# A change to a kernel

A Trainium2 kernel in Tile. Each change is traced through the code before it is run; then its result is given, and at the end why.

## The inputs

From the reference program:

~~~python
D_MODEL = 1024
BATCH = 1
SEQ = 1024
DEPTH = 1
GRID_W = 64
CTX_LEN = 256
N_BRANCH = 4
BRANCH_W = D_MODEL // 4
S5_GROUP = 16
S5_GROUPS = BRANCH_W // S5_GROUP
S5_STATE = 64
NA_HEAD_DIM = 64
NA_HEADS = BRANCH_W // NA_HEAD_DIM
NA_WIN_ROWS = 8
NA_WIN_COLS = 16
NA_SCALE = NA_HEAD_DIM ** -0.5
CONV_W = 3
CHUNK = 128
SGU_GROUPS = 4
SGU_GROUP_W = BRANCH_W // SGU_GROUPS
D_FF = 4 * D_MODEL
N_MOD = 6
EPS = 1e-6
NEG_INF = -1e30
N_SLOTS = 9
IN_W = N_SLOTS * BRANCH_W + N_BRANCH * D_MODEL
SPLIT_IDX = tuple(BRANCH_W * k for k in range(1, N_SLOTS + 1))
kernel_name = 'hybrid_diffusion_parallel_mixer'
_first_inputs = setup_inputs
_narrow_inputs = setup_inputs
~~~

The reference program's inputs, by name, type and shape:

~~~text
x: float32 [1, 1024, 1024]
c: float32 [1, 1024]
ctx: float32 [1, 256, 1024]
c_ctx: float32 [1024]
ada_w: float32 [1, 1024, 6144]
ada_b: float32 [1, 6144]
norm_g: float32 [1, 2, 1024]
final_g: float32 [1024]
w_in: float32 [1, 1024, 6400]
w_branch: float32 [1, 4, 256, 1024]
w_out: float32 [1, 1024, 1024]
s5_lam_re: float32 [1, 2, 16, 64]
s5_lam_im: float32 [1, 2, 16, 64]
s5_log_dt: float32 [1, 2, 16]
s5_b_re: float32 [1, 2, 16, 64, 16]
s5_b_im: float32 [1, 2, 16, 64, 16]
s5_c_re: float32 [1, 2, 16, 16, 64]
s5_c_im: float32 [1, 2, 16, 16, 64]
s5_d: float32 [1, 256]
s5_glu_w: float32 [1, 256, 256]
s5_glu_b: float32 [1, 256]
na_rpb: float32 [1, 4, 15, 31]
conv_w: float32 [1, 3, 256]
sgu_ln_g: float32 [1, 256]
sgu_ln_b: float32 [1, 256]
sgu_w: float32 [1, 4, 128, 128]
sgu_b: float32 [1, 4, 128]
w_ff1: float32 [1, 1024, 4096]
w_ff2: float32 [1, 4096, 1024]
~~~

## The kernel

This version passes the check below. Parts that the changes do not touch are left out, as marked.

~~~python
import math
from contextlib import ExitStack
import numpy as np
import concourse.bass as bass
import concourse.tile as tile
from concourse import mybir
from concourse.masks import make_identity
from concourse._compat import with_exitstack
F32 = mybir.dt.float32
F32R = mybir.dt.float32r
I32 = mybir.dt.int32
AF = mybir.ActivationFunctionType
# ... lines 13 to 17 left out
L = 1024
LC = 256
NK = 8
EPS = 1e-6
NEG = -1e30
MAGIC = 12582912.0
TWO_PI = 2.0 * math.pi
PI_LO = 3.1415925
def _parts(value, bits):
    out = []
    rest = value
    for b in bits:
        m, e = math.frexp(rest)
        p = math.ldexp(math.floor(m * (1 << b)), e - b)
        out.append(p)
        rest -= p
# ... lines 34 to 39 stand in the diff
LN2_PARTS = _parts(math.log(2.0), (11, 12))
@with_exitstack
def tile_backbone(ctx: ExitStack, tc: tile.TileContext, a: dict, out: bass.AP):
    nc = tc.nc
    V = nc.vector
    S = nc.scalar
    G = nc.gpsimd
    T = nc.tensor
    def pool(name, **kw):
        return tc.tile_pool(name=name, bufs=kw.pop("bufs", 1), **kw)
    def tt(o, x, y, op):
        V.tensor_tensor(out=o, in0=x, in1=y, op=op)
    def ts(o, x, s1, op0, s2=None, op1=None, eng=None):
        kw = {} if op1 is None else {"op1": op1}
        (eng or V).tensor_scalar(out=o, in0=x, scalar1=s1, scalar2=s2, op0=op0, **kw)
    def stt(o, x, s, y, op0, op1):
        V.scalar_tensor_tensor(out=o, in0=x, scalar=s, in1=y, op0=op0, op1=op1)
    def split(hi, lo, src):
        S.activation(hi, src, AF.Copy)
        tt(lo, src, hi.bitcast(F32), ALU.subtract)
    def mm3(acc, w, x, start, stop):
        T.matmul(acc, w[0], x[0], start=start, stop=False)
        T.matmul(acc, w[0], x[1], start=False, stop=False)
# ... lines 63 to 69 stand in the diff
    ones = const.tile([128, 128], F32, name="ones")
    V.memset(ones, 1.0)
    onec = ones[:, 0:1]
    sil = const.tile([128, NK, 2], F32, name="sil")
    ngt = const.tile([128, 2, NK], F32, name="ngt")
    fgt = const.tile([128, NK], F32, name="fgt")
    adab = const.tile([128, 6 * NK], F32, name="adab")
    mod0 = const.tile([128, 2, 2, NK], F32, name="mod0")
    modl = []
    for i in range(4):
        modl.append(const.tile([128, NK], F32, name=f"modl{i}"))
    ud = dram.tile([16, 16, 8, 160], F32, name="ud")
    yd = dram.tile([16, 16, 8, 128], F32, name="yd")
# ... lines 83 to 88 stand in the diff
        ts(y.bitcast(I32), y.bitcast(I32), -1, ALU.mult, 0x5F3759DF, ALU.add)
        yield
        for _ in range(3):
            tt(q, y, y, ALU.mult)
            yield
            stt(q, q, -0.5, v, ALU.mult, ALU.mult)
            yield
            stt(y, q, 1.5, y, ALU.add, ALU.mult)
            yield
    def rsqrt_table(y, v, q):
        V.reciprocal(y, v)
        S.activation(y, y, AF.Sqrt)
        tt(q, y, y, ALU.mult)
        stt(q, q, -0.5, v, ALU.mult, ALU.mult)
        stt(y, q, 1.5, y, ALU.add, ALU.mult)
    def rsqrt(y, v, q, beside=()):
        for _ in rsqrt_steps(y, v, q):
            next(beside, END) if beside else None
    def fexp(o, x, t1, t2, ti):
        ts(t1, x, 1.0 / math.log(2.0), ALU.mult, MAGIC, ALU.add)
        yield
        ts(t1, t1, -MAGIC, ALU.add)
        yield
        stt(t2, t1, -LN2_PARTS[0], x, ALU.mult, ALU.add)
        yield
        stt(t2, t1, -LN2_PARTS[1], t2, ALU.mult, ALU.add)
        yield
        stt(t2, t1, -LN2_PARTS[2], t2, ALU.mult, ALU.add)
        ts(t1, t1, -127.0, ALU.max, 127.0, ALU.min)
        yield
        ts(o, t2, 1.0 / 5040.0, ALU.mult, 1.0 / 720.0, ALU.add)
        ts(t1, t1, 127.0, ALU.add)
        yield
        V.tensor_copy(ti, t1)
        for n in (120.0, 24.0, 6.0, 2.0, 1.0, 1.0):
            tt(o, o, t2, ALU.mult)
            yield
            ts(o, o, 1.0 / n, ALU.add)
            if n == 120.0:
                ts(ti, ti, 23, ALU.logical_shift_left)
# ... lines 129 to 131 left out
    def together(*chains):
        chains = list(chains)
        while chains:
            chains = [c for c in chains if next(c, END) is not END]
    def load_chunk(src, dma=None):
        raw = wpool.tile([128, 1024], F32, tag="raw", name="raw")
        (dma or nc.sync).dma_start(raw, src)
        return raw
    def load_w(src, shape):
        raw = load_chunk(src)
        hi = wpool.tile([128, 1024], F32R, tag="whi", name="whi")
        lo = wpool.tile([128, 1024], F32R, tag="wlo", name="wlo")
        split(hi, lo, raw)
        pat = dict(k=shape)
        return (hi.rearrange("p (k c) -> p k c", **pat), lo.rearrange("p (k c) -> p k c", **pat))
    def w_in(chunk):
        return load_w(a["w_in"][chunk], 8)
    right = ExitStack()
    P_al = right.enter_context(pool("p_al", side="right"))
    P_y = right.enter_context(pool("p_y", bufs=2, side="right", reuse_waits="tile"))
    alh = P_al.tile([128, NK, L], F32R, name="alh")
    all_ = P_al.tile([128, NK, L], F32R, name="all")
    psS = ExitStack()
    pq = psS.enter_context(tc.tile_pool(name="psS", bufs=1, space=PSUM, reuse_waits="tile"))
# ... lines 156 to 159 left out
    def ps_mm():
        return pp.tile([128, 512], F32, tag="mm", name="mm")
    def ps_t():
        return pp.tile([128, 512], F32, tag="t", name="pt")
    def ps_s():
        return pp.tile([128, 1024], F32, tag="s", name="sc", bufs=1)
    P_r = ExitStack()
    acp = P_r.enter_context(pool("p_ac", side="right"))
    ach = acp.tile([128, NK, LC], F32R, name="ach")
    acl = acp.tile([128, NK, LC], F32R, name="acl")
    P_v = ExitStack()
    pv = P_v.enter_context(pool("p_v"))
    vtok = pv.tile([128, 10, 256], F32, name="vtok")
    kctx = [pv.tile([128, LC], F32R, name=f"kctx{h}") for h in range(4)]
# ... lines 174 to 194 stand in the diff
        q = st.tile([128, ntile], F32, name=f"{tagp}_q")
        ts(v, ss, 1.0 / D, ALU.mult, EPS, ALU.add)
        if table:
            rsqrt_table(y, v, q)
        else:
            rsqrt(y, v, q, beside)
        return y
    def diag(st, y, t, bufs=2):
        dg = st.tile([128, 128], F32, tag="dg", name="dg", bufs=bufs)
        ts(dg, ident, y[:, t : t + 1], ALU.mult)
        return dg
    def bcast_rows(st, y, n, ps):
        rb = ps()
        for t in range(n):
            T.matmul(rb[:, t * 128 : (t + 1) * 128], ones, diag(st, y, t), start=True, stop=True)
        return rb
    def s5_params(prm):
        names = "dt z0 z1 t1 t2 mg den cr ci a0 a1 b0 b1".split()
        q = {n: s5p.tile([128, 16], F32, name=f"s5_{n}") for n in names}
        ti = s5p.tile([128, 16], I32, name="s5_ti")
        yield from fexp(q["dt"], ld, q["t1"], q["t2"], ti)
# ... lines 216 to 219 left out
        def angle(i, t1, t2):
            ts(t1, q["z1"], 1.0 / TWO_PI, ALU.mult, 0.25 * i, ALU.add)
            yield
            ts(t1, t1, MAGIC, ALU.add)
            yield
            ts(t1, t1, -MAGIC, ALU.add)
            yield
            x = q["z1"]
            for p in PI_PARTS:
                stt(t2, t1, -p, x, ALU.mult, ALU.add)
                yield
                x = t2
            if i:
                ts(t2, t2, 0.5 * math.pi, ALU.add)
                yield
            ts(sc[:, i], t2, -PI_LO, ALU.max, PI_LO, ALU.min)
        def den():
# ... lines 237 to 241 left out
            V.reciprocal(q["den"], q["den"])
        r8 = s5p.tile([128, 16], F32, name="r8")
        def magnitude():
            yield from fexp(q["mg"], q["z0"], q["t1"], q["t2"], ti)
# ... lines 246 to 260 left out
        def powers():
# ... lines 262 to 266 left out
            for n in (1, 2, 4):
                br = pwr[:, n : n + 1].to_broadcast([128, n, 16]) if n > 1 else pwr[:, 1:2]
                bi = pwi[:, n : n + 1].to_broadcast([128, n, 16]) if n > 1 else pwi[:, 1:2]
                t0, t1 = ta[:, 0, :n], ta[:, 1, :n]
# ... lines 271 to 289 left out
        def phasors():
            steps = [(sc[:, 1], sc[:, 0])] + [(e1r[:, i], e1i[:, i]) for i in range(2)] + [(epr[:, i], epi[:, i]) for i in range(8)]
# ... lines 292 to 300 left out
        def scale():
            yield
            ts(q["dt"], pwr[:, 1], -1.0, ALU.add)
            tt(q["b0"], pwi[:, 1], li, ALU.mult)
            yield
            tt(q["cr"], q["dt"], lr, ALU.mult)
            tt(q["ci"], pwi[:, 1], lr, ALU.mult)
            yield
            tt(q["cr"], q["cr"], q["b0"], ALU.add)
            tt(q["dt"], q["dt"], li, ALU.mult)
            yield
            tt(q["cr"], q["cr"], q["den"], ALU.mult)
            tt(q["ci"], q["ci"], q["dt"], ALU.subtract)
            yield
            tt(q["ci"], q["ci"], q["den"], ALU.mult)
# ... lines 316 to 350 left out
    class Norm:
# ... lines 352 to 356 left out
        def square(self, k):
            sq = st.tile([128, 512], F32, tag="sqa" if k == 0 else "sq", name="sq", bufs=1 if k == 0 else 2)[:, : self.n]
            if self.eng is G:
                G.tensor_tensor(out=sq, in0=self.src(k), in1=self.src(k), op=ALU.mult)
            else:
                S.activation(sq, self.src(k), AF.Square)
            self.sqs.append(sq)
        def add(self, eng=None):
            (eng or self.eng).tensor_tensor(out=self.sqs[0], in0=self.sqs[0], in1=self.sqs.pop(1), op=ALU.add)
        def sums(self, ks=range(NK), eng=None):
# ... lines 367 to 370 left out
        def total(self):
            for i, v in enumerate(self.sqs):
                for t in range(self.ntile):
                    T.matmul(self.ss[:, t : t + 1], v[:, t * 128 : (t + 1) * 128], onec,
                             start=(i == 0 and t == 0), stop=(i == 1 and t == self.ntile - 1))
        def rstd(self, beside=()):
            self.y = finish_rstd(st, self.ss[:, : self.ntile], self.ntile, self.tagp, beside=beside)
        def diags(self):
            self.dgs = [diag(st, self.y, t, 4) for t in range(self.ntile)]
        def spread(self):
            self.rb = self.ps()[:, : self.n]
            for t, dg in enumerate(self.dgs):
                T.matmul(self.rb[:, t * 128 : (t + 1) * 128], ones, dg, start=True, stop=True)
# ... lines 384 to 386 left out
    def x_mod(nrm, c0, ks, between=None):
        def scale(k):
            stt(nrm.src(k), nrm.src(k), mod0[:, 0, 1, k : k + 1], nrm.rb, ALU.mult, ALU.mult)
        scale(ks[0])
        for i, k in enumerate(ks):
# ... lines 392 to 395 left out
            hi, lo = alh[:, k, c0 : c0 + 512], all_[:, k, c0 : c0 + 512]
# ... lines 397 to 399 left out
    def c_mod(ks):
        rb = n1.rb
        def scale(k):
            stt(xc(k), xc(k), mod0[:, 1, 1, k : k + 1], rb, ALU.mult, ALU.mult)
# ... lines 404 to 410 left out
    class ModGroup:
# ... lines 412 to 435 left out
        def flip(self):
# ... lines 437 to 439 left out
            ks = slice(2 * g, 2 * g + 2)
# ... lines 441 to 443 left out
    def proj(w, half, ps=ps_mm):
        acc = ps()
# ... lines 446 to 450 left out
        acc = ps_mm()
# ... lines 452 to 454 left out
    def k_stacks(acc, n, dst):
        for h in range(2):
            src = acc[64 * h : 64 * h + 64, :n]
            hi = dst(h)[64 * h : 64 * h + 64]
            lo = dst(h)[64 - 64 * h : 128 - 64 * h]
# ... lines 460 to 523 left out
        for nm, src in (("r", wr), ("i", wi)):
# ... lines 525 to 551 left out
        xs = []
# ... lines 553 to 579 left out
        V.tensor_tensor_scan(out=flat(xr), data0=flat(rt), data1=flat(pr_), initial=0.0, op0=ALU.mult, op1=ALU.add)
        V.tensor_tensor_scan(out=flat(xi), data0=flat(rt), data1=flat(pi_), initial=0.0, op0=ALU.mult, op1=ALU.add)
# ... lines 582 to 598 left out
        py = ps_t()
# ... lines 600 to 608 left out
    def token_major(slot, hi, lo):
        for b in range(2):
            raw = load_chunk(a["w_in"][2 * slot + b])
            cs = slice(b * 128, (b + 1) * 128)
            split(hi[:, :, cs], lo[:, :, cs], raw.rearrange("p (k c) -> p k c", k=8))
    def token_tiles(x, t0, n, hi, lo, emit, dst0):
        accs = [ps_mm() for _ in range(n // 2)]
        for k in range(NK):
            for t in range(n):
# ... lines 618 to 620 left out
                first, last = k == 0 and t % 2 == 0, k == NK - 1 and t % 2 == 1
# ... lines 622 to 624 left out
        for i, acc in enumerate(accs):
            emit(dst0 + 2 * i, acc)
    xl = (alh, all_)
# ... lines 628 to 636 left out
    def bank(tag):
# ... lines 638 to 643 left out
    def v_step(x, accs, t0, n, k):
        for t in range(n):
            o = accs[t // 2][:, (t % 2) * 256 : (t % 2) * 256 + 256]
            xs = slice((t0 + t) * 128, (t0 + t + 1) * 128)
            first, last = k == 0 and t % 2 == 0, k == NK - 1 and t % 2 == 1
# ... lines 649 to 653 left out
        xs = slice(512 * half, 512 * half + 512)
# ... lines 655 to 657 left out
    def split_w(raw, eng=G):
        hi = wpool.tile([128, 1024], F32R, tag="whi", name="whi")
        lo = wpool.tile([128, 1024], F32R, tag="wlo", name="wlo")
        S.activation(hi, raw, AF.Copy)
        eng.tensor_tensor(out=lo, in0=raw, in1=hi.bitcast(F32), op=ALU.subtract)
# ... lines 663 to 667 left out
        eng.tensor_tensor(out=vwl[:, :, cs], in0=raw.rearrange("p (k c) -> p k c", k=8), in1=vwh[:, :, cs].bitcast(F32), op=ALU.subtract)
    def warm(n):
        for _ in range(n):
            T.matmul(wb[:, :128], ones, ones, start=True, stop=True)
    def v(k):
        return lambda: v_step(xl, b_v, 4 * cur, 4, k)
# ... lines 674 to 695 left out
        for _ in range(7):
# ... lines 697 to 768 left out
        for _ in prm_steps:
# ... lines 770 to 783 left out
            kt = st.tile([128, LC], F32, tag="sq", name="kt", bufs=2)
# ... lines 785 to 789 left out
    pp = psA.enter_context(tc.tile_pool(name="psA", bufs=3, space=PSUM, reuse_waits="tile"))
    P_s5 = ExitStack()
    s5 = P_s5.enter_context(pool("p_s5", reuse_waits="tile"))
    P_r.close()
    P_cs = ExitStack()
    cs = P_cs.enter_context(pool("p_cs", side="right", reuse_waits="tile"))
    done = {}
    def sgu():
# ... lines 798 to 803 left out
        vs = cs.tile([128, 8, 256], F32, name="vs")
        st6 = cs.tile([128, 8, 6], F32, name="st6")
        mv = cs.tile([128, 8, 2], F32, name="mv")
        rs = cs.tile([128, 8], F32, name="sgrs")
# ... lines 808 to 817 left out
        for t0 in (0, 4):
# ... lines 819 to 880 left out
    def s5_tail(s5):
# ... lines 882 to 902 left out
        nxt = load_y(0, 0)
        yield
        yield
        for blk in range(2):
            for half in range(2):
                y, u = nxt
                if (blk, half) != (1, 1):
                    nxt = load_y(blk + half, 1 - half)
# ... lines 911 to 936 left out
    def attention(at):
# ... lines 938 to 942 left out
        for pair in range(2):
            ks = [at.tile([128, L], F32R, tag=f"ks{h}", name=f"ks{h}") for h in range(2)]
# ... lines 945 to 962 left out
            for half in range(2):
                acc = proj(w, half)
                xs = slice(half * 512, half * 512 + 512)
                for h in range(2):
                    src = acc[64 * h : 64 * h + 64, :]
                    for d in range(2):
                        ds = slice(64 * d, 64 * d + 64)
# ... lines 970 to 979 left out
            def scores(i):
# ... lines 981 to 985 left out
                for h in range(2):
# ... lines 987 to 1001 left out
                    V.tensor_tensor_reduce(
                        out=e[:, 256 : 256 + nb], in0=sc[:, 256 : 256 + nb],
                        in1=bt[h][:, bias0 : bias0 + nr].rearrange("p s c -> p (s c)"),
                        scale=1.0, scalar=m[:, 0:1], op0=ALU.add, op1=ALU.max, accum_out=m[:, 1:2])
# ... lines 1006 to 1048 left out
            for i in range(8):
                nxt = scores(i + 1) if i < 7 else None
# ... lines 1051 to 1056 left out
    def side():
# ... lines 1058 to 1061 left out
        with pool("p_st", reuse_waits="tile") as st5:
            yield from s5_tail(st5)
        with pool("p_att", reuse_waits="tile") as at:
            yield from attention(at)
        P_v.close()
    def wb_load(gp, br, dq):
        hi = gp.tile([128, 2, 256], F32R, tag=f"gwh{br % 2}", name=f"gwh{br}")
        lo = gp.tile([128, 2, 256], F32R, tag=f"gwl{br % 2}", name=f"gwl{br}")
        raw = wpool.tile([128, 1024], F32, tag="raw", name="raw")
# ... lines 1071 to 1074 left out
    def gates(gp, branches, first, last):
        wyc = {}
        late = None
        def merge(br, y, d, half, sg, pm, new, end):
            ds = slice(d % 2 * 128, d % 2 * 128 + 128)
# ... lines 1080 to 1093 left out
        for d in range(NK):
# ... lines 1095 to 1097 left out
            for bi, (br, y) in enumerate(branches):
                w = w_in(18 + 8 * br + d)
                for half in range(2):
# ... lines 1101 to 1107 left out
                    late = (br, y, d, half, sg, pm, first and bi == 0, bi == len(branches) - 1)
# ... lines 1109 to 1118 left out
    def mods(gp):
        def load(mi, qr, i):
            raw = gp.tile([128, 2, 256], F32, tag="mraw", name="mraw", bufs=2)
            G.dma_start(raw, a["ada2"][mi, i * 256 : (i + 1) * 256, qr * 256 : (qr + 1) * 256].rearrange("(k p) c -> p k c", p=128))
            return raw
        todo = [(mi, qr, i) for mi in range(4) for qr in range(4) for i in range(4)]
        nxt = load(*todo[0])
        for n, (mi, qr, i) in enumerate(todo):
            raw = nxt
            if n + 1 < len(todo):
                nxt = load(*todo[n + 1])
            if i == 0:
                macc = gp.tile([128, 256], F32, tag="macc", name="mlacc", bufs=1)
                ts(macc, raw[:, 0], sil[:, 0, 0:1], ALU.mult)
            else:
                stt(macc, raw[:, 0], sil[:, 2 * i, 0:1], macc, ALU.mult, ALU.add)
            stt(macc, raw[:, 1], sil[:, 2 * i + 1, 0:1], macc, ALU.mult, ALU.add)
            yield
            if i < 3:
                continue
            pc = ps_t()
            for q in range(2):
                T.matmul(pc[:, q : q + 1], macc[:, q * 128 : (q + 1) * 128], onec, start=True, stop=True)
            c0 = 2 * qr
            tt(modl[mi][:, c0 : c0 + 2], pc[:, :2], adab[:, 16 + 8 * mi + c0 : 18 + 8 * mi + c0], ALU.add)
            if mi == 2 and qr == 3:
                stt(modl[2], modl[2], 1.0, ngt[:, 1], ALU.add, ALU.mult)
    chain = side()
    def weave(main, *others):
        left = [0.0] * len(others)
        for _ in main:
            for i, (gen, rate) in enumerate(others):
                left[i] += rate
                while left[i] >= 1.0:
                    left[i] -= 1.0
                    next(gen, END)
    weave(conv(), (chain, R_CONV))
    weave(sgu(), (chain, R_CONV))
    P_cs.close()
    with pool("p_g1", side="right", reuse_waits="tile") as gp:
        mod_steps = mods(gp)
        weave(gates(gp, ((2, done["conv"]), (3, done["sgu"])), True, None), (chain, R_G1), (mod_steps, R_MODS))
        y0 = late_y(gp, 0)
        weave(gates(gp, ((0, y0),), False, None), (chain, R_G1), (mod_steps, R_MODS))
        for gen in (chain, mod_steps):
            for _ in gen:
                pass
    P_m = ExitStack()
    mp = P_m.enter_context(pool("p_m", reuse_waits="tile"))
    mh = mp.tile([128, NK, L], F32R, name="mh")
    ml = mp.tile([128, NK, L], F32R, name="ml")
    with pool("p_g2", side="right", reuse_waits="tile") as gp:
        y1 = late_y(gp, 1)
        for _ in gates(gp, ((1, y1),), False, (mh, ml)):
# ... lines 1173 to 1307 stand in the diff
    def cols(v, k):
        return c(f(v).reshape(k, 128).T)
    w_in = f(inp["w_in"])[0]
    rpb = f(inp["na_rpb"])[0]
    pad = np.zeros((4, 15, 127), np.float32)
    pad[:, :, 48:79] = rpb
    toep = np.stack([pad[:, :, 63 - q : 127 - q] for q in range(64)], axis=1)
    rpbt = np.concatenate([toep[:, :, 1:15], toep[:, :, 0:14]], axis=1).reshape(4, 128, 14, 64)
    amask = np.zeros((128, 64), np.float32)
    for q in range(64):
        s = min(max(q - 8, 0), 48)
        m = np.full(64, NEG, np.float32)
# ... lines 1320 to 1322 left out
    ada = f(inp["ada_w"])[0]
    def dp(v):
        return c(np.moveaxis(f(v)[0], 1, 2).reshape((128, 16) + f(v).shape[4:]))
    d = {
        "xT": c(f(inp["x"])[0].T),
        "ctxT": c(f(inp["ctx"])[0].T),
        "cc": c(np.stack([cols(f(inp["c"])[0], 8), cols(inp["c_ctx"], 8)], axis=-1)),
        "ada01": c(ada[:, :2048].reshape(8, 128, 2, 4, 2, 128).transpose(3, 1, 0, 2, 4, 5).reshape(4, 128, 8, 512)),
        "ada2": c(np.moveaxis(ada[:, 2048:].reshape(1024, 4, 1024), 1, 0)),
        "adab": cols(f(inp["ada_b"])[0], 48),
        "ng": c(np.stack([cols(f(inp["norm_g"])[0, i], 8) for i in range(2)], axis=1)),
        "fg": cols(inp["final_g"], 8),
        "w_in": c(w_in.reshape(8, 128, 50, 128).transpose(2, 1, 0, 3).reshape(50, 128, 1024)),
# ... lines 1336 to 1342 stand in the diff
        "s5br": c(f(inp["s5_b_re"])[0].transpose(0, 2, 1, 3).reshape(128, 16, 16)),
        "s5bi": c(f(inp["s5_b_im"])[0].transpose(0, 2, 1, 3).reshape(128, 16, 16)),
        "s5cr": c(f(inp["s5_c_re"])[0].transpose(0, 3, 1, 2).reshape(128, 16, 16)),
        "s5ci": c(f(inp["s5_c_im"])[0].transpose(0, 3, 1, 2).reshape(128, 16, 16)),
        "s5d": cols(f(inp["s5_d"])[0], 2),
        "gluw": c(f(inp["s5_glu_w"])[0].reshape(2, 128, 256).transpose(1, 0, 2)),
        "glub": cols(f(inp["s5_glu_b"])[0], 2),
        "rpbt": c(rpbt),
        "amask": amask,
        "cw": c(f(inp["conv_w"])[0].reshape(3, 2, 128).transpose(2, 1, 0)),
        "lng": c(np.broadcast_to(f(inp["sgu_ln_g"])[0], (128, 256))),
        "lnb": c(np.broadcast_to(f(inp["sgu_ln_b"])[0], (128, 256))),
        "sguw": c(f(inp["sgu_w"])[0].transpose(2, 0, 1)),
        "sgub": c(np.repeat(f(inp["sgu_b"])[0].reshape(2, 2, 128), 64, axis=1).transpose(1, 0, 2)),
    }
    return d
def kernel(**inputs):
# ... lines 1360 to 1366 left out
    out = nc.dram_tensor("out_0", (D, L), F32, kind="ExternalOutput").ap()
# ... lines 1368 to 1370 left out
    return np.ascontiguousarray(r.results[0]["out_0"].T)[None]
~~~

## The check

Each version is built for the chip and then run in the instruction-level simulator with its race detector on. The run must end, and the outputs must be finite and agree with the reference within bounds. A version can fail by a data race, a semaphore race, a deadlock, NaN or inf, wrong values, a read of memory that it has not written, or a refusal by the build. The simulator fills memory that was never written with NaN and refuses most reads of bytes that still belong to an earlier tile. Tile gives a tile its slot at its first write; tiles of one tag take their slots in the order in which the code first writes them, while other ready work may be reordered; a deadlock over slots is found when the kernel is built.

## Change 1, to the kernel above

~~~diff
--- before.py
+++ after.py
@@ -34,6 +34,7 @@
     out.append(float(np.float32(rest)))
     return out
 PI_PARTS = _parts(TWO_PI, (9, 11, 11))
+PRO = 10
 R_CONV = 2
 R_G1 = 2.1
 R_MODS = 1.35
@@ -63,7 +64,8 @@
         T.matmul(acc, w[1], x[0], start=False, stop=stop)
     END = object()
     const = ctx.enter_context(pool("const"))
-    wpool = ctx.enter_context(pool("wpool", bufs=2))
+    P_w = ExitStack()
+    wpool = P_w.enter_context(pool("wpool", bufs=2, reuse_waits="tile"))
     dram = ctx.enter_context(tc.tile_pool(name="dscr", bufs=1, space=DRAM))
     ident = const.tile([128, 128], F32, name="ident")
     make_identity(nc, ident)
@@ -83,6 +85,9 @@
     kd = dram.tile([4, 128, 240], F32, name="kd")
     pmd = dram.tile([8, 128, 1024], F32, name="pmd")
     ysd = dram.tile([2, 128, 2, 1024], F32, name="ysd")
+    hld = dram.tile([128, NK, L], F32, name="hld")
+    m1d = dram.tile([PRO, 128, 512], F32, name="m1d")
+    hopd = [dram.tile([16, 128, 512], F32, name=f"hop{j}") for j in range(7)]
     def rsqrt_steps(y, v, q):
         ts(y.bitcast(I32), v.bitcast(I32), 1, ALU.logical_shift_right)
         yield
@@ -174,21 +179,20 @@
     P_prm = ExitStack()
     s5p = P_prm.enter_context(pool("p_prm"))
     run = {}
-    def sum_sq(sp, ss, x, k, n, eng):
-        nt = n // 128
+    def sum_sq(sp, x, k, eng, tag="sq", bufs=3):
+        sq = sp.tile([128, 512], F32, tag=tag, name="sq", bufs=bufs)
+        S.activation(sq, x, AF.Square)
         if k == 0:
-            run["sq"] = sp.tile([128, 512], F32, tag="sqa", name="sqa", bufs=1)
-            S.activation(run["sq"][:, :n], x, AF.Square)
-            return
-        sq = sp.tile([128, 512], F32, tag="sq", name="sq", bufs=2)
-        S.activation(sq[:, :n], x, AF.Square)
-        if k < NK - 1:
-            eng.tensor_tensor(out=run["sq"][:, :n], in0=run["sq"][:, :n], in1=sq[:, :n], op=ALU.add)
-            return
-        for i, v in enumerate((run["sq"], sq)):
-            for t in range(nt):
+            run["sq"] = sq
+        elif k < NK - 1:
+            eng.tensor_tensor(out=run["sq"], in0=run["sq"], in1=sq, op=ALU.add)
+        else:
+            run["last"] = sq
+    def sq_total(ss):
+        for i, v in enumerate((run["sq"], run["last"])):
+            for t in range(4):
                 T.matmul(ss[:, t : t + 1], v[:, t * 128 : (t + 1) * 128], onec,
-                         start=(i == 0 and t == 0), stop=(i == 1 and t == nt - 1))
+                         start=(i == 0 and t == 0), stop=(i == 1 and t == 3))
     def finish_rstd(st, ss, ntile, tagp, table=False, beside=()):
         v = st.tile([128, ntile], F32, name=f"{tagp}_v")
         y = st.tile([128, ntile], F32, name=f"{tagp}_y")
@@ -1173,135 +1177,482 @@
             pass
     right.close()
     psA.close()
+    tc_order = ExitStack()
+    tc_order.enter_context(tc.manual_schedule())
     right = ExitStack()
     P_hl = right.enter_context(pool("p_hl", side="right", reuse_waits="tile"))
-    hl = P_hl.tile([128, NK, L], F32, name="hl")
-    blh = P_hl.tile([128, NK, L], F32R, name="blh")
-    bll = P_hl.tile([128, NK, L], F32R, name="bll")
+    box = {"hl": P_hl.tile([128, NK, L], F32, tag="hl", name="hl")}
+    P_xa = right.enter_context(pool("p_xa", side="right", reuse_waits="tile"))
+    def x_op(pool_, j):
+        return [pool_.tile([128, 4, 512], F32R, tag=f"x{p}{j}", name=f"x{p}{j}") for p in "hl"]
+    xo = [x_op(P_xa, 0), x_op(P_xa, 1)]
+    fp = right.enter_context(pool("p_f1", side="right", reuse_waits="tile"))
     psB = ExitStack()
     pp = psB.enter_context(tc.tile_pool(name="psB", bufs=6, space=PSUM, reuse_waits="tile"))
+    T1s, T2s = slice(0, 512), slice(512, 1024)
     def ps_n():
         return pp.tile([128, 512], F32, tag="n", name="pn", bufs=2)
-    def second_norm(dp, ss, half):
-        xs = slice(half * 512, half * 512 + 512)
-        y = finish_rstd(dp, ss[:, :4], 4, f"rd{half}")
+    steps = []
+    todo = {}
+    def defer(n, f):
+        todo.setdefault(n, []).append(f)
+    def visits(us, js, sums=()):
+        vs = [dict(u=u, js=tuple(js), first=len(steps), pro=u < PRO) for u in us]
+        steps.extend((v, j) for j in js for v in vs)
+        for v, at in zip(vs, sums):
+            for what, n in zip((4, 3, 2, 5), at):
+                if what in js or what in (2, 3):
+                    defer(v["first"] + n, lambda v=v, what=what: weight_sum(v, what))
+        return vs
+    everyone = []
+    for u in range(0, PRO, 2):
+        everyone += visits((u, u + 1), (0, 1))
+    for u in range(PRO):
+        everyone += visits((u,), (2, 3, 4, 5, 6), ((-5, -4, -3, -2),))
+    for u in range(PRO, 16):
+        everyone += visits((u,), range(7), ((-3, -2, -1, 0),))
+    for u in range(16, 28, 2):
+        everyone += visits((u, u + 1), range(7), ((-3, -2, -1, 2), (-1, 0, 1, 3)))
+    for u in (28, 30):
+        everyone += visits((u, u + 1), (0, 1, 2, 4, 6), ((-3, -2, -1, 0), (-1, 0, 1, 0)))
+    for u in (28, 30):
+        everyone += visits((u, u + 1), (3, 5), ((0, -6, -5, -3), (0, -5, -4, -2)))
+    def t_(tag, bufs, name=None, where=None):
+        return (where or fp).tile([128, 512], F32, tag=tag, name=name or tag, bufs=bufs)
+    def fetch(v):
+        u = v["u"]
+        v["q"] = {}
+        for c in range(1 if v["js"] == (0, 1) else 2):
+            src = a["w_ff1"][2 * u + c] if u < 16 else a["w_ff2"][u - 16, c]
+            for k in range(2):
+                q = v["q"][c, k] = t_(f"q{c}{k}", 3, where=hp if c else fp)
+                nc.sync.dma_start(q, src[:, 512 * k : 512 * k + 512])
+    def weight_sum(v, what):
+        q = v["q"]
+        def add(o, x, y, op=ALU.subtract):
+            G.tensor_tensor(out=o, in0=x, in1=y, op=op)
+        if what == 4:
+            q["s3"] = t_("s3", 2, where=hp)
+            add(q["s3"], q[0, 0], q[1, 0])
+        elif what == 3:
+            add(q[1, 0], q[1, 0], q[1, 1], ALU.add)
+        elif what == 2:
+            add(q[0, 0], q[1, 0], q[0, 0])
+        else:
+            add(q[0, 1], q[0, 1], q[0, 0])
+    WHERE = {0: (0, 0), 1: (0, 1), 2: (0, 0), 3: (1, 0), 4: "s3", 5: (0, 1), 6: (1, 1)}
+    aops = {}
+    def prep(n):
+        v, j = steps[n]
+        hi = fp.tile([128, 512], F32R, tag="ah", name="ah", bufs=3)
+        lo = fp.tile([128, 512], F32R, tag="al", name="al", bufs=3)
+        split(hi, lo, v["q"][WHERE[j]])
+        aops[n] = (hi, lo)
+    live = {}
+    def product(n):
+        v, j = steps[n]
+        c = live.setdefault(v["u"], {})
+        name = "Z" if j == 1 or (v["pro"] and j == 0) else "Y" if j in (3, 5) else "X"
+        first = j in (0, 3) or (j == 1 and not v["pro"]) or (j == 2 and v["pro"])
+        if first:
+            c[name] = ps_mm()
+        bank = c[name]
+        hi, lo = aops.pop(n)
+        xh, xl = xo[j]
+        for k in range(4):
+            ks = slice(k * 128, k * 128 + 128)
+            T.matmul(bank, hi[:, ks], xh[:, k], start=first and k == 0, stop=False, skip_group_check=True)
+            T.matmul(bank, hi[:, ks], xl[:, k], start=False, stop=False, skip_group_check=True)
+            T.matmul(bank, lo[:, ks], xh[:, k], start=False, stop=k == 3, skip_group_check=True)
+    P_d = ExitStack()
+    dp = P_d.enter_context(pool("p_d", reuse_waits="tile"))
+    def second_scale(v, k, rb):
+        stt(v, v, modl[2][:, k : k + 1], rb, ALU.mult, ALU.mult)
+    def second_hi(v, k, x):
+        S.activation(x[0][:, k % 4], v, AF.Identity, bias=modl[1][:, k : k + 1])
+    def second_lo(v, k, x):
+        stt(x[1][:, k % 4], v, modl[1][:, k : k + 1], x[0][:, k % 4].bitcast(F32), ALU.add, ALU.subtract)
+    def first_half():
+        hl = box["hl"]
+        sq_total(box["ss"])
+        yield
+        y = finish_rstd(dp, box["ss"][:, :4], 4, "rd0")
         yield
         rb = bcast_rows(dp, y, 4, ps_n)
         yield
         for k in range(NK):
-            t1 = dp.tile([128, 512], F32, tag="t1", name="t1", bufs=2)
-            b = modl[1][:, k : k + 1]
-            hi = blh[:, k, xs]
-            stt(t1, hl[:, k, xs], modl[2][:, k : k + 1], rb, ALU.mult, ALU.mult)
-            S.activation(hi, t1, AF.Identity, bias=b)
-            stt(bll[:, k, xs], t1, b, hi.bitcast(F32), ALU.add, ALU.subtract)
-            yield
-    P_d = ExitStack()
-    dp = P_d.enter_context(pool("p_d", side="right", reuse_waits="tile"))
-    norm2 = []
-    for half in range(2):
-        xs = slice(half * 512, half * 512 + 512)
-        ss = ps_n()
-        for d in range(NK):
-            w = load_w(a["w_out"][d], 8)
-            acc = ps_mm()
-            for k in range(NK):
-                mm3(acc, (w[0][:, k], w[1][:, k]), (mh[:, k, xs], ml[:, k, xs]), k == 0, k == NK - 1)
-            xin = dp.tile([128, 512], F32, tag="xin", name="xin", bufs=2)
-            G.dma_start(xin, a["xT"][d * 128 : (d + 1) * 128, xs])
-            stt(hl[:, d, xs], acc, modl[0][:, d : d + 1], xin, ALU.mult, ALU.add)
-            sum_sq(dp, ss, hl[:, d, xs], d, 512, G)
-            for g in norm2:
-                next(g, END)
-                next(g, END)
-        norm2 = [second_norm(dp, ss, half)]
+            v = hl[:, k, T1s]
+            second_scale(v, k, rb)
+            second_hi(v, k, xo[k // 4])
+            if k:
+                second_lo(hl[:, k - 1, T1s], k - 1, xo[(k - 1) // 4])
+            yield
+        second_lo(hl[:, 7, T1s], 7, xo[1])
+        yield
+    outs = [(half, d) for half in range(2) for d in range(NK)]
+    w_raw = {}
+    w_split = {}
+    accs = {}
+    def w_load(i):
+        w_raw[i] = load_chunk(a["w_out"][outs[i][1]])
+    def w_prep(i):
+        hi = wpool.tile([128, 1024], F32R, tag="whi", name="whi")
+        lo = wpool.tile([128, 1024], F32R, tag="wlo", name="wlo")
+        split(hi, lo, w_raw.pop(i))
+        w_split[i] = tuple(w.rearrange("p (k c) -> p k c", k=8) for w in (hi, lo))
+    def out_evac(i):
+        half, d = outs[i]
+        xs = T2s if half else T1s
+        h = box["hl"][:, d, xs]
+        stt(h, accs.pop(i), modl[0][:, d : d + 1], xins.pop(i), ALU.mult, ALU.add)
+        nc.sync.dma_start(hld[:, d, xs], h)
+        sum_sq(dp, h, d, G)
+    xins = {}
+    def x_load(i):
+        half, d = outs[i]
+        xins[i] = dp.tile([128, 512], F32, tag="xin", name="xin", bufs=3)
+        nc.sync.dma_start(xins[i], a["xT"][d * 128 : (d + 1) * 128, T2s if half else T1s])
+    norm = None
+    w_load(0)
+    w_load(1)
+    w_prep(0)
+    x_load(0)
+    for i, (half, d) in enumerate(outs):
+        xs = T2s if half else T1s
+        acc = accs[i] = ps_mm()
+        w = w_split.pop(i)
+        for k in range(NK):
+            mm3(acc, (w[0][:, k], w[1][:, k]), (mh[:, k, xs], ml[:, k, xs]), k == 0, k == NK - 1)
+        if i:
+            out_evac(i - 1)
+        if i + 1 < len(outs):
+            x_load(i + 1)
+            w_prep(i + 1)
+        if i + 2 < len(outs):
+            w_load(i + 2)
+        if i == NK:
+            box["ss"] = ps_n()
+            norm = first_half()
+        if norm:
+            next(norm, END)
+            next(norm, END)
+        if i == len(outs) - 4:
+            for v in everyone[:2]:
+                fetch(v)
+        if i == len(outs) - 1:
+            for _ in norm:
+                pass
+            for n in range(2):
+                prep(n)
+    out_evac(len(outs) - 1)
+    product(0)
+    box["ss"] = ps_n()
+    sq_total(box["ss"])
+    P_d.close()
     P_m.close()
-    NB = 16
-    with pool("p_f", reuse_waits="tile") as fp:
-        def ff1(w1, half, more=()):
-            xs = slice(half * 512, half * 512 + 512)
-            hh = fp.tile([128, 2, 512], F32R, tag=f"hh{half}", name=f"hh{half}", bufs=2)
-            hlw = fp.tile([128, 2, 512], F32R, tag=f"hlw{half}", name=f"hlw{half}", bufs=2)
-            for c in range(2):
-                acc = ps_mm()
-                w = w1[c]
-                for k in range(NK):
-                    mm3(acc, (w[0][:, k], w[1][:, k]), (blh[:, k, xs], bll[:, k, xs]), k == 0, k == NK - 1)
-                r = fp.tile([128, 512], F32, tag="r", name="r", bufs=3)
-                S.activation(r, acc, AF.Relu)
-                S.activation(r, r, AF.Square)
-                split(hh[:, c], hlw[:, c], r)
-                if more:
-                    next(more, END)
-                    next(more, END)
-            return hh, hlw
-        def ff2_weights(b):
-            w2 = []
-            for c in range(2):
-                raw = load_chunk(a["w_ff2"][2 * b + c])
-                hi = fp.tile([128, 1024], F32R, tag="w2h", name="w2h", bufs=3)
-                lo = fp.tile([128, 1024], F32R, tag="w2l", name="w2l", bufs=3)
-                split(hi, lo, raw)
-                w2.append((hi, lo))
-            return w2
-        def ff2(w2, h1, t0, n):
-            xs, hs = slice(t0, t0 + n), slice(t0 % 512, t0 % 512 + n)
+    P_w.close()
+    P_xb = ExitStack()
+    xbp = P_xb.enter_context(pool("p_xb", reuse_waits="tile"))
+    hp = P_xb.enter_context(pool("p_f2", reuse_waits="tile"))
+    xo += [x_op(xbp, j) for j in range(2, 7)]
+    def hid():
+        return t_("t", 6, where=hp)
+    def mtile():
+        return t_("m", 4)
+    def operand_hi(j, k, src):
+        S.activation(xo[j][0][:, k], src, AF.Copy)
+    def operand_lo(j, k, src, eng=None):
+        xh, xl = xo[j]
+        (eng or V).tensor_tensor(out=xl[:, k], in0=src, in1=xh[:, k].bitcast(F32), op=ALU.subtract)
+    def second_half():
+        hl = box["hl"]
+        y = finish_rstd(hp, box["ss"][:, :4], 4, "rd1")
+        dgs = hid()
+        for t in range(4):
+            ts(dgs[:, t * 128 : (t + 1) * 128], ident, y[:, t : t + 1], ALU.mult)
+        bd = hp.tile([128, 4], F32, name="bd")
+        tt(bd, modl[1][:, 4:8], modl[1][:, 0:4], ALU.subtract)
+        yield
+        rb = ps_n()
+        for t in range(4):
+            T.matmul(rb[:, t * 128 : (t + 1) * 128], ones, dgs[:, t * 128 : (t + 1) * 128], start=True, stop=True)
+        yield
+        t1 = {}
+        def v(k, half):
+            return hl[:, k, T2s if half else T1s]
+        def b2(k):
+            return modl[1][:, k + 4 : k + 5]
+        def late(k):
+            t2 = hid()
+            stt(t2, v(k + 4, 1), b2(k), t1[k], ALU.add, ALU.subtract)
+            operand_hi(2, k, t2)
+            operand_hi(3, k, t1[k])
+            operand_lo(3, k, t1[k], G)
+            t1[k] = t2
+        for k in range(4):
+            second_scale(v(k, 1), k, rb)
+            second_scale(v(k + 4, 1), k + 4, rb)
+            t1[k] = hid()
+            G.tensor_tensor(out=t1[k], in0=v(k, 1), in1=v(k, 0), op=ALU.subtract)
+            second_hi(v(k + 4, 1), k + 4, xo[5])
+            yield
+            if k:
+                operand_lo(2, k - 1, t1[k - 1])
+            second_lo(v(k + 4, 1), k + 4, xo[5])
+            late(k)
+            yield
+            if k:
+                stt(t1[k - 1], v(k + 3, 0), b2(k - 1), t1[k - 1], ALU.add, ALU.subtract)
+                operand_hi(6, k - 1, t1[k - 1])
+                operand_lo(6, k - 1, t1[k - 1], G)
+        operand_lo(2, 3, t1[3])
+        yield
+        stt(t1[3], v(7, 0), b2(3), t1[3], ALU.add, ALU.subtract)
+        operand_hi(6, 3, t1[3])
+        operand_lo(6, 3, t1[3], G)
+        t3 = {}
+        for k in range(4):
+            t3[k] = hid()
+            stt(t3[k], v(k + 4, 1), bd[:, k : k + 1], v(k, 1), ALU.add, ALU.subtract)
+            operand_hi(4, k, t3[k])
+            if k:
+                operand_lo(4, k - 1, t3[k - 1])
+            yield
+        operand_lo(4, 3, t3[3])
+        yield
+    def square(o, x):
+        S.activation(o, x, AF.Relu)
+        S.activation(o, o, AF.Square)
+    def square_v(x):
+        stt(x, x, 0.0, x, ALU.max, ALU.mult)
+    def save(j, u, x):
+        nc.sync.dma_start(hopd[j][u], x)
+    def padd(o, x, y, op=ALU.add):
+        G.tensor_tensor(out=o, in0=x, in1=y, op=op)
+    def after1(n, u, j, c, pro):
+        if j == 0:
+            c["m1"] = mtile()
+            S.activation(c["m1"], c["Z" if pro else "X"], AF.Copy)
+            if pro:
+                nc.sync.dma_start(m1d[u], c["m1"])
+        elif j == 1:
+            h = c["h11"] = hid()
+            if pro:
+                square(h, c["Z"])
+            else:
+                tt(h, c["Z"], c["m1"], ALU.add)
+                square_v(h)
+            save(0, u, h)
+        elif j in (2, 4):
+            m = c["u2" if j == 2 else "u3"] = mtile()
+            if pro:
+                tt(m, c["X"], c["m1"], ALU.add)
+            else:
+                S.activation(m, c["X"], AF.Copy)
+            if j == 4:
+                c["h22"] = hid()
+                defer(n, lambda: padd(c["h22"], m, c["m5"]))
+                defer(n + 1, lambda: (square(c["h22"], c["h22"]), save(5, u, c["h22"])))
+        elif j == 3:
+            c["m5"] = mtile()
+            S.activation(c["m5"], c["Y"], AF.Copy)
+            if pro:
+                c["h11"] = hid()
+                nc.sync.dma_start(c["h11"], hopd[0][u])
+        elif j == 5:
+            h = c["h12"] = hid()
+            tt(h, c["Y"], c["u2"], ALU.add)
+            if pro:
+                square(h, h)
+            else:
+                square_v(h)
+            def t3():
+                t = hid()
+                padd(t, c["h22"], h, ALU.subtract)
+                save(4, u, t)
+            def t1():
+                padd(h, h, c["h11"], ALU.subtract)
+                save(3, u, h)
+            def t2():
+                c["t2"] = hid()
+                tt(c["t2"], c["h22"], h, ALU.subtract)
+                save(2, u, c["t2"])
+            def t4():
+                t = hid()
+                tt(t, c["h21"], c["t2"], ALU.subtract)
+                save(6, u, t)
+            for k, f in enumerate((t3, t1, t2, t4)):
+                defer(n + 1 + k, f)
+        else:
+            h = c["h21"] = hid()
+            if pro:
+                tt(h, c["X"], c["m1"], ALU.add)
+                square(h, h)
+            else:
+                square(h, c["X"])
+            save(1, u, h)
+    def after2(n, u, j, c):
+        d = 2 * (u % 4)
+        s1, s2 = modl[3][:, d : d + 1], modl[3][:, d + 1 : d + 2]
+        o11, o12, o21, o22 = (box["hl"][:, e, xs] for e in (d, d + 1) for xs in (T1s, T2s))
+        def part(bank, s, o, eng=None):
+            m = mtile()
+            S.activation(m, bank, AF.Copy, scale=s)
+            if eng:
+                eng.tensor_tensor(out=o, in0=o, in1=m, op=ALU.add)
+            else:
+                defer(n + 1, lambda: padd(o, o, m))
+        def whole(bank, s, o):
+            stt(o, bank, s, o, ALU.mult, ALU.add)
+        last = u >= 28
+        if j == 0:
+            part(c["X"], s1, o11)
+        elif j == 1:
+            whole(c["Z"], s1, o11)
+            if last:
+                defer(n + 2, lambda: norm_part(n + 2, d, 0))
+        elif j == 2:
+            part(c["X"], s1, o12)
+        elif j == 3:
+            part(c["Y"], s2, o22, V if last else None)
+            if last:
+                norm_part(n, d + 1, 1)
+        elif j == 4:
+            part(c["X"], s2, o22)
+        elif j == 5:
+            whole(c["Y"], s1, o12)
+            if last:
+                norm_part(n, d, 1)
+        else:
+            whole(c["X"], s2, o21)
+            if last:
+                norm_part(n, d + 1, 0)
+    done_parts = [0, 0]
+    def norm_part(n, d, half):
+        v = box["hl"][:, d, T2s if half else T1s]
+        sum_sq(hp, v, done_parts[half], V, "t", 6)
+        S.activation(v, v, AF.Copy, scale=fgt[:, d : d + 1])
+        done_parts[half] += 1
+        if done_parts[half] == NK:
+            last_norm(n, half)
+    def last_norm(n, half):
+        xs = T2s if half else T1s
+        ov = out.rearrange("(k p) t -> p k t", p=128)
+        c = {}
+        def total():
+            c["ss"] = ps_n()
+            sq_total(c["ss"])
+        def rstd():
+            c["y"] = finish_rstd(hp, c["ss"][:, :4], 4, f"rf{half}", True)
+            c["dg"] = hid()
+            for t in range(4):
+                ts(c["dg"][:, t * 128 : (t + 1) * 128], ident, c["y"][:, t : t + 1], ALU.mult)
+        def spread():
+            c["rb"] = ps_n()
+            for t in range(4):
+                sl = slice(t * 128, (t + 1) * 128)
+                T.matmul(c["rb"][:, sl], ones, c["dg"][:, sl], start=True, stop=True)
+            c["rs"] = hid()
+            S.activation(c["rs"], c["rb"], AF.Copy)
+        def scale(d, eng, queue):
+            v = box["hl"][:, d : d + 2, xs]
+            src = c["rs"] if eng is G else c["rb"]
+            eng.tensor_tensor(out=v, in0=v, in1=src.unsqueeze(1).to_broadcast([128, 2, 512]), op=ALU.mult)
+            queue.dma_start(ov[:, d : d + 2, xs], v)
+        if half:
+            total()
+            rstd()
+            spread()
+            for d, eng, queue in ((0, V, nc.sync), (2, G, nc.scalar), (4, V, nc.sync), (6, V, nc.sync)):
+                scale(d, eng, queue)
+        else:
+            defer(n + 1, total)
+            defer(n + 2, rstd)
+            defer(n + 3, spread)
+            for k in range(4):
+                defer(n + 4 + k // 2, lambda k=k: scale(2 * k, (G, V)[k % 2], nc.sync))
+    refills = []
+    def refill_task(j, q, kb):
+        c = {}
+        def load():
+            c["t"] = hid()
+            nc.sync.dma_start(c["t"], hopd[j][4 * kb + q])
+        def hi():
+            if q == 0:
+                xo[j] = x_op(P_xa if j < 2 else xbp, j)
+            operand_hi(j, q, c["t"])
+        def lo():
+            operand_lo(j, q, c["t"])
+        return load, hi, lo
+    second = second_half()
+    one = fp.tile([128, 1], F32, name="one")
+    fetched = 2
+    queue = []
+    waiting = []
+    pace = 0.0
+    N = len(steps)
+    for n in range(N + 1):
+        if n < N:
+            v, j = steps[n]
+            u = v["u"]
+            while fetched < len(everyone) and everyone[fetched]["first"] <= n + 9:
+                fetch(everyone[fetched])
+                fetched += 1
+            if n:
+                product(n)
+        if n:
+            w, i = steps[n - 1]
+            e = w["u"]
+            if e < 16:
+                after1(n, e, i, live[e], w["pro"])
+            else:
+                after2(n, e, i, live[e])
+            nxt = steps[n - 1 + 1 :]
+            if e in (15, 17 + 2, 23, 27):
+                kb = (e - 15) // 4
+                queue += [refill_task(i, q, kb) for q in range(4)]
+        if n < 2 * PRO:
+            if n:
+                next(second, END)
+            if n > 3:
+                next(second, END)
+        elif n == 2 * PRO:
+            for _ in second:
+                pass
+            box["hl"] = P_hl.tile([128, NK, L], F32, tag="hl", name="hl")
             for d in range(NK):
-                ds = slice(d * 128, d * 128 + 128)
-                acc = ps_mm()[:, :n]
-                for c in range(2):
-                    mm3(acc, (w2[c][0][:, ds], w2[c][1][:, ds]), (h1[0][:, c, hs], h1[1][:, c, hs]), c == 0, c == 1)
-                stt(hl[:, d, xs], acc, modl[3][:, d : d + 1], hl[:, d, xs], ALU.mult, ALU.add)
-                yield d
-        def last_norm(w2, h1, t0, n, end):
-            xs = slice(t0, t0 + n)
-            nt = n // 128
-            ss = ps_n()
-            for d in ff2(w2, h1, t0, n):
-                v = hl[:, d, xs]
-                sum_sq(fp, ss, v, d, n, V)
-                S.activation(v, v, AF.Copy, scale=fgt[:, d : d + 1])
-            y = finish_rstd(fp, ss[:, :nt], nt, f"rf{t0}", True)
-            rb = bcast_rows(fp, y, nt, ps_n)[:, :n]
-            rs = fp.tile([128, 512], F32, tag="r", name="rs", bufs=3)[:, :n]
-            S.activation(rs, rb, AF.Copy)
-            ov = out.rearrange("(k p) t -> p k t", p=128)
-            for i, d in enumerate(range(0, NK, 2)):
-                v = hl[:, d : d + 2, xs]
-                if end and i != 1:
-                    tt(v, v, rb.unsqueeze(1).to_broadcast([128, 2, n]), ALU.mult)
-                else:
-                    G.tensor_tensor(out=v, in0=v, in1=rs.unsqueeze(1).to_broadcast([128, 2, n]), op=ALU.mult)
-                (nc.scalar if end and i == 1 else nc.sync).dma_start(ov[:, d : d + 2, xs], v)
-        one = fp.tile([128, 1], F32, name="one")
-        S.activation(one, onec, AF.Sqrt)
-        for b in range(NB):
-            w1 = [load_w(a["w_ff1"][2 * b + c], 8) for c in range(2)]
-            if b == 0:
-                more = norm2[0]
-                h0 = ff1(w1, 0, more)
-                w2 = ff2_weights(b)
-                for _ in ff2(w2, h0, 0, 512):
-                    next(more, END)
-                P_d.close()
-                for _ in ff2(w2, ff1(w1, 1), 512, 512):
-                    pass
-                continue
-            h0 = ff1(w1, 0)
-            if b < NB - 1:
-                h1 = ff1(w1, 1)
-                w2 = ff2_weights(b)
-                for half, h in ((0, h0), (1, h1)):
-                    for _ in ff2(w2, h, half * 512, 512):
-                        pass
-            else:
-                w2 = ff2_weights(b)
-                last_norm(w2, h0, 0, 512, False)
-                h1 = ff1(w1, 1)
-                last_norm(w2, h1, 512, 256, False)
-                last_norm(w2, h1, 768, 256, True)
+                nc.sync.dma_start(box["hl"][:, d], hld[:, d])
+            S.activation(one, onec, AF.Sqrt)
+        if n < N and 2 * PRO - 2 <= n:
+            if n + 1 < N and steps[n + 1][0]["pro"] and steps[n + 1][1] == 2:
+                x = steps[n + 1][0]["u"]
+                live[x]["m1"] = mtile()
+                nc.sync.dma_start(live[x]["m1"], m1d[x])
+        if n + 2 < N:
+            prep(n + 2)
+        for f in todo.pop(n, ()):
+            f()
+        while n in todo:
+            for f in todo.pop(n):
+                f()
+        if queue or waiting:
+            pace += 1.5 if n > 150 else 2
+            while pace >= 1.0:
+                pace -= 1.0
+                if queue and len(waiting) < 4:
+                    waiting.append(queue.pop(0))
+                    waiting[-1][0]()
+                if len(waiting) > 2 or (waiting and not queue):
+                    x = waiting.pop(0)
+                    x[1]()
+                    x[2]()
+    for n in sorted(todo):
+        for f in todo[n]:
+            f()
+    tc_order.close()
     right.close()
     psB.close()
+    P_xb.close()
 def _layout(inp):
     f = np.asarray
     c = np.ascontiguousarray
@@ -1336,7 +1687,7 @@
         "wbr": c(f(inp["w_branch"])[0].reshape(4, 2, 128, 4, 256).transpose(0, 3, 2, 1, 4).reshape(16, 128, 512)),
         "w_out": c(f(inp["w_out"])[0].reshape(8, 128, 8, 128).transpose(2, 1, 0, 3).reshape(8, 128, 1024)),
         "w_ff1": c(f(inp["w_ff1"])[0].reshape(8, 128, 32, 128).transpose(2, 1, 0, 3).reshape(32, 128, 1024)),
-        "w_ff2": c(f(inp["w_ff2"])[0].reshape(32, 128, 1024)),
+        "w_ff2": c(f(inp["w_ff2"])[0].reshape(4, 4, 2, 128, 4, 2, 128).transpose(0, 4, 5, 3, 2, 1, 6).reshape(16, 2, 128, 1024)),
         "s5lr": dp(inp["s5_lam_re"]),
         "s5li": dp(inp["s5_lam_im"]),
         "s5ld": c(np.broadcast_to(f(inp["s5_log_dt"])[0][:, None, :], (2, 64, 16)).reshape(128, 16)),
~~~

### Trace

1. The diff, in order.
 - `PRO = 10` is a new constant.
 - `wpool` moves to its own stack `P_w`.
 - DRAM scratch `hld`, `m1d` and `hopd[0..6]` is added.
 - `sum_sq` keeps its state in the shared `run["sq"]` and `run["last"]`; `sq_total` does the ones matmuls.
 - The feed-forward is rewritten under `tc.manual_schedule()` as seven block products per unit. It has step list `steps`, deferred work `todo`, weight tags `q00..q11` (bufs 3), `ah`/`al` (3), `s3` (2), `t` (6), `m` (4), PSUM `mm` (6) and `n` (2), and operands `xo[0..6]`.
 - The hidden blocks go out through `hopd` and return in `refill_task`.
 - The final norm is split by half.
 - `w_ff2` is re-laid out to `(16, 2, 128, 1024)`.

2. Is the seven-product algebra right? With q00=A11, q01=A12, q10=A21, q11=A22, `weight_sum` gives s3=A11-A21, S1=A21+A22, S2=S1-A11, S4=A12-S2. The operands are B11, B21, T2=B22-T1, T1=B12-B11, T3=B22-B12, B22 and B21-T2. X collects M1+M6+M7+M4', and Y collects M5+M3. `after1` saves h11, h21, T2, T1, T3, h22 and h21-T2 under `hopd` 0 to 6, the meanings `xo[0..6]` need. This holds.

3. Does the weight layout agree? Hidden index is kb*1024+q*256+c*128+p. The transpose leaves `(4kb+d4, oc, p, (c q m))`, so each half of 512 is one c with four q blocks. `after2` uses `d = 2 * (u % 4)`. These match.

4. Does `product(n)` overwrite a bank before `after(n-1)` reads it? A single unit goes X,Z,X,Y,X,Y,X (prologue part X,Y,X,Y,X), and pairs alternate units. No two consecutive steps share a bank. A full pair takes six `mm` tiles. The next pair's first X comes at step first+14, after the last read of v0's X in iteration first+13. Closed.

5. Are weights changed before `prep` reads them? `prep(n + 2)` precedes `todo.pop(n)`. For a late pair, v0: prep(j0) is at first-2 and S2 at first-1; prep(j1) is at first, S4 at first+2 after prep(j2) of that iteration, and prep(j5) at first+8. In-place sums follow their raw reads. Closed.

6. Step numbers: prologue pairs 0..19; units 0-9 use 20..69; units 10-15 use 70..111, with u15 at 105..111. Pairs then start at 112, 126, 140, 154, 168, 182; 28/29 at 196, 30/31 at 206, then (3,5) visits at 216 and 220. N is 224.

7. Does the early fetch block the sync queue for ever at the start? At n=0 visits 2..5 are fetched, and visit 5's q01 reuses visit 2's slot, read by prep(6) in iteration 4. Before that prep the `t` tiles are dgs, h11(u0), t1[0], h11(u1), t2(0), t1[1]: exactly 6. No instruction ahead of prep(6) needs a seventh slot or a later sync DMA. At n=3, visit 7 waits for prep(10) at n=8, and released t1 slots keep the live count at 6. This start closes.

8. The same question once refills run. `fetch` triggers on `everyone[fetched]["first"] <= n + 9`, so u18 and u19 (first 126) are fetched at n=117. `q01` has 3 slots, holding u15, u16 and u17. u18 takes u15's, and u19 must take u16's. The last reader of u16's q01 is `prep` for j=5: step 112+10=122, emitted at iteration 120. The sync DMA for u19 q01 therefore waits on ScalarE and VectorE work emitted at iteration 120.

9. What else sits on sync behind it? Refill loads use `nc.sync.dma_start(c["t"], hopd[j][4 * kb + q])`. The first refill tasks appear at n=106 (u15, j=0). Pace is 2, so tasks 2(n-106) and 2(n-106)+1 load in iteration n. Tasks 22 and 23 load at n=117, after that iteration's fetch. Each is consumed when two more are loaded, so `x[1]()` for task 22 is emitted at n=118.

10. Consumption is `operand_hi`, an `S.activation` on ScalarE. At n=118 it waits for task 22's load. That load sits on sync behind u19's q01 DMA, which waits for prep(122). That prep begins with `S.activation(hi, src, AF.Copy)` at iteration 120, behind task 22's activation on ScalarE. The Trainium skill's PSUM page says ScalarE's queue is strict FIFO, and the DMA page says semaphore waits for a DMA happen on the issuing sequencer. So the cycle is: SP q01 fetch, ScalarE prep(122), ScalarE refill hi, SP refill load.

11. Could another slot or reordering open it? u17's q01 is read later still (step 123). Every SBUF slot of tag `q01` is counted, and the block is under `manual_schedule()`, which by its name keeps code order; its definition is not printed. If it fixed one global order instead, the fetch would still precede its releasing read. The cycle also recurs. At n=131, u21's q01 waits for prep(136) at 134, while kb=1 task 6 loads at 131 behind it and its hi is emitted at 132.

12. Remaining place: the shared `run`. The eighth half-0 part is u31 j=6, step 215, at n=216, and `last_norm(216, 0)` defers `total` to 217. Iteration 217 first runs `after2` for step 216 (u28, j=3), whose `norm_part(n, d + 1, 1)` calls `sum_sq` with k=0 and rebinds `run["sq"]`. Only then does `todo.pop(217)` run `sq_total`, which reads half 1's first square plus half 0's last one. That is two of eight terms, so half 0's scale would be about twice too large. This is certain in the traced code if the program builds and runs.

13. `hp` when first called: the two early fetches have c=0 only, so `hp` is not needed yet. `m1` reloads begin at n=19 for step 20, into a fresh `m` tile before the read at 21. Both close.

14. Weighing: the slot cycle of steps 8 to 10 is met at build time, before any value is compared. The clobbered sum of step 12 would give wrong finite values if the scheduler somehow let the fetch pass. The forecast is a deadlock over slots, with wrong values as the second candidate.

Verdict before the run: it deadlocks (chance of passing: 3 in 100).

### Result

The version deadlocked.

~~~text
DeadlockException: Deadlock detected!
Tile t_11178 (needed by I-11179, InstTensorTensor from kernel.py::52) is waiting for a slot of tag 't' (without tag= or offset=, a tile's tag is its name) of pool 'p_f2' (bufs=6); all of that tag's slots are held by t_11078, t_11097, t_11121, t_11154, t_11156, t_11170.
If the tiles on a line above must be live at the same time, raise bufs= for their tag or give some of them another tag.
  line 1719, in kernel: with tile.TileContext(nc) as tc:
~~~

## Trying a fix

No trace step found this stop. `t_11178` is u14's `c["t2"]`, written by `tt` in iteration 107. Counting back, its six holders are u14's h22, h12 and h21 (`t_11078`, `t_11097`, `t_11121`), two refill loads (`t_11154`, `t_11156`) and u15's h11 (`t_11170`). The added line `if len(waiting) > 2 or (waiting and not queue):` keeps two loads until iteration 107 ends; `t2` must come first. One load may wait there; T3 of u15 at 112 has the same limit. More buffers would press on SBUF, so a shallower window until u15 ends is preferred. Two further faults stand behind it: the sync cycle of steps 8 to 10, cured by issuing refill loads from the scalar queue, and the rebound `run["sq"]` of step 12, cured by capturing the pair.

~~~diff
--- before.py
+++ after.py
@@ -189,6 +189,6 @@
         else:
             run["last"] = sq
-    def sq_total(ss):
-        for i, v in enumerate((run["sq"], run["last"])):
+    def sq_total(ss, pair=None):
+        for i, v in enumerate(pair or (run["sq"], run["last"])):
             for t in range(4):
                 T.matmul(ss[:, t : t + 1], v[:, t * 128 : (t + 1) * 128], onec,
@@ -1539,8 +1539,9 @@
         xs = T2s if half else T1s
         ov = out.rearrange("(k p) t -> p k t", p=128)
+        pair = (run["sq"], run["last"])
         c = {}
         def total():
             c["ss"] = ps_n()
-            sq_total(c["ss"])
+            sq_total(c["ss"], pair)
         def rstd():
             c["y"] = finish_rstd(hp, c["ss"][:, :4], 4, f"rf{half}", True)
@@ -1577,5 +1578,5 @@
         def load():
             c["t"] = hid()
-            nc.sync.dma_start(c["t"], hopd[j][4 * kb + q])
+            nc.scalar.dma_start(c["t"], hopd[j][4 * kb + q])
         def hi():
             if q == 0:
@@ -1643,5 +1644,5 @@
                     waiting.append(queue.pop(0))
                     waiting[-1][0]()
-                if len(waiting) > 2 or (waiting and not queue):
+                if len(waiting) > (1 if n < 116 else 2) or (waiting and not queue):
                     x = waiting.pop(0)
                     x[1]()
~~~

With one load waiting, `t` peaks at exactly six at iterations 107 and 112. Refills still finish ahead of their products: eleven are consumed by iteration 111, where four are needed. The blocked weight fetches at 117 and later no longer stand before a refill load, and each half's sum reads its own pair. No SBUF is added. The remaining risks are a miscounted slot late in the schedule and a value fault that the build stop hid; passing is somewhat more likely than not. Chance of passing: 66 in 100.

The patched version passed the check.

The run confirms that the three mends (four hunks, two of them for the captured pair) together let the kernel build and agree with the reference; the patched version was not run on a chip. The shallower window cures the shortage of `t` slots for the check and keeps the change. It gives up one refill load in flight until n=116. No run tested the scalar-queue hunk or the captured pair alone, so neither is proven necessary.

## Why change 1 failed

The case is decided by a count in the order of the code, in this manually ordered block: a tile holds its slot until its last reader, and a seventh tile's first write to a tag with six slots cannot start when each holder's release needs that write, or work held behind it on its engine. An instruction that would free its own inputs still needs a slot for its output first. The rule comes from the check's description of slots and from the message. Before the change, there was no tag `t` in this block: the hidden blocks went straight from `ff1` to `ff2`, and no refill stream shared their slots.

Two more rules bear on the other hunks. A DMA that waits on its issuing queue holds back every later DMA there, so a load must not stand behind a fetch whose slot is freed by work that needs the load. A deferred reader must keep the tile itself, or look it up under a name that is not bound anew before it runs, since `run["sq"]` is looked up when `sq_total` is called, after the other half has bound it anew.

On a chip. The build stops while the instructions are being ordered, so no program exists and nothing reaches a chip.

The trace in hindsight. The forecast of a deadlock over slots was right. Its cause was wrong: steps 8 to 10 decided it on a `q01` fetch at n=117, while the build stopped on tag `t` at n=107.

Step 14 is false where it says "the slot cycle of steps 8 to 10 is met at build time"; a shortage of `t` tiles was met ten iterations earlier. Step 7 counted `t` only for the start, and step 9 noted refills from n=106 without adding them to unit 14's tiles.

The `q01` counts recompute correctly, but no run reached that cycle: the patched version also moves the refill loads off the sync queue. Step 11 rested partly on a guess about `manual_schedule()`. The overwritten `run["sq"]` of step 12 is a real second fault by the code; it was mended together with the first, and never run alone.

To carry over. When a manually ordered kernel lets a prefetch stream share a tag with computed tiles, count the live tiles of that tag in code order at the iteration where the stream starts. Include the previous unit's deferred work and the destination of the instruction that would free its own inputs.
